# Expert-index selection in the PEER router: axis order and operand widths of the one-hot lookup

A Trainium2 kernel in Tile, reviewed for correctness before it was run.

## The reference

~~~python
import math
import jax, jax.numpy as jnp
from jax import lax
import numpy as np
D_MODEL = 1024
BATCH = 1
SEQ = 256
DEPTH = 2
HEAD_DIM = 64
A_HEADS = 6
A_KV_HEADS = 2
B_HEADS = 6
C_HEADS = 4
C_KV_HEADS = 2
MIX_WIDTH = HEAD_DIM * (A_HEADS + B_HEADS + C_HEADS)
PROJ_WIDTHS = (A_HEADS * HEAD_DIM, A_KV_HEADS * HEAD_DIM, A_KV_HEADS * HEAD_DIM,
               B_HEADS * HEAD_DIM, B_HEADS * HEAD_DIM, B_HEADS * HEAD_DIM,
               C_HEADS * HEAD_DIM, C_KV_HEADS * HEAD_DIM, C_KV_HEADS * HEAD_DIM)
PROJ_WIDTH = sum(PROJ_WIDTHS)
ROPE_THETA = 10000.0
GRID_W = 64
Q_BLOCK = 128
DILATED_PATTERNS = ((128, 1), (512, 4), (2048, 16))
LOCAL_HALF_WINDOW = 128
LOCAL_BLOCK = 128
PEER_HEADS = 8
N_KEYS = 128
N_EXPERTS = N_KEYS * N_KEYS
PEER_TOPK = 16
PEER_DK = 128
PEER_CHUNK = 128
NORM_EPS = 1e-6
NEG_INF = -1e30
ATTN_SCALE = HEAD_DIM ** -0.5
kernel_name = "hybrid_parallel_heads_peer_encoder"
def _rms(x):
    xf = x.astype(jnp.float32)
    y = xf * lax.rsqrt(jnp.mean(xf * xf, axis=-1, keepdims=True) + NORM_EPS)
    return y.astype(x.dtype)
def rms_norm(x, g):
    return _rms(x) * g.astype(x.dtype)
def _inv_freq(dim):
    return ROPE_THETA ** (-jnp.arange(0, dim, 2, dtype=jnp.float32) / dim)
def _rope(x, ang):
    half = x.shape[-1] // 2
    c = jnp.cos(ang)[None, :, None, :].astype(x.dtype)
    s = jnp.sin(ang)[None, :, None, :].astype(x.dtype)
    x1, x2 = x[..., :half], x[..., half:]
    return jnp.concatenate([x1 * c - x2 * s, x1 * s + x2 * c], axis=-1)
def rope_1d(x):
    pos = jnp.arange(x.shape[1], dtype=jnp.float32)
    return _rope(x, pos[:, None] * _inv_freq(HEAD_DIM)[None, :])
def rope_axial(x):
    seq = x.shape[1]
    rows = seq // GRID_W
    row = jnp.repeat(jnp.arange(rows, dtype=jnp.float32), GRID_W)
    col = jnp.tile(jnp.arange(GRID_W, dtype=jnp.float32), rows)
    half = HEAD_DIM // 2
    f = _inv_freq(half)
    return jnp.concatenate([_rope(x[..., :half], row[:, None] * f[None, :]),
                            _rope(x[..., half:], col[:, None] * f[None, :])], axis=-1)
def full_gqa(q, k, v):
    bsz, seq, h, dh = q.shape
    kv = k.shape[2]
    g = h // kv
    nb = seq // Q_BLOCK
    qb = q.reshape(bsz, nb, Q_BLOCK, kv, g, dh).transpose(1, 0, 2, 3, 4, 5)
    def block(qi):
        s = jnp.einsum('bqkgd,bskd->bkgqs', qi, k).astype(jnp.float32) * ATTN_SCALE
        p = jax.nn.softmax(s, axis=-1)
        return jnp.einsum('bkgqs,bskd->bqkgd', p.astype(v.dtype), v)
    o = lax.map(block, qb)
    return o.transpose(1, 0, 2, 3, 4, 5).reshape(bsz, seq, h, dh)
def banded_attn(q, k, v, half_window, block, sink=None):
    n, length, h, dh = q.shape
    kv = k.shape[2]
    g = h // kv
    nb = -(-length // block)
    lp = nb * block
    pad = lp - length
    qp = jnp.pad(q, ((0, 0), (0, pad), (0, 0), (0, 0))).reshape(n, nb, block, kv, g, dh)
    def kv_blocks(t):
        tp = jnp.pad(t, ((0, 0), (block, pad + block), (0, 0), (0, 0))).reshape(n, nb + 2, block, kv, dh)
        return jnp.concatenate([tp[:, :-2], tp[:, 1:-1], tp[:, 2:]], axis=2)
    kb, vb = kv_blocks(k), kv_blocks(v)
    qi = jnp.arange(lp).reshape(nb, block)
    kj = (jnp.arange(nb)[:, None] - 1) * block + jnp.arange(3 * block)[None, :]
    mask = ((jnp.abs(qi[:, :, None] - kj[:, None, :]) <= half_window)
            & (kj[:, None, :] >= 0) & (kj[:, None, :] < length))
    s = jnp.einsum('nbqkgd,nbckd->nbkgqc', qp, kb).astype(jnp.float32) * ATTN_SCALE
    s = jnp.where(mask[None, :, None, None], s, NEG_INF)
    m = jnp.max(s, axis=-1)
    if sink is not None:
        sink_b = sink.astype(jnp.float32).reshape(1, 1, kv, g, 1)
        m = jnp.maximum(m, sink_b)
    p = jnp.exp(s - m[..., None])
    l = jnp.sum(p, axis=-1)
    if sink is not None:
        l = l + jnp.exp(sink_b - m)
    o = jnp.einsum('nbkgqc,nbckd->nbqkgd', p.astype(vb.dtype), vb).astype(jnp.float32)
    o = o / l.transpose(0, 1, 4, 2, 3)[..., None]
    lse = (m + jnp.log(l)).transpose(0, 1, 4, 2, 3).reshape(n, lp, h)
    o = o.reshape(n, lp, h, dh)
    return o[:, :length].astype(q.dtype), lse[:, :length]
def dilated_attn(q, k, v):
    bsz, seq, h, dh = q.shape
    outs, lses = [], []
    for window, r in DILATED_PATTERNS:
        length = seq // r
        half = window // (2 * r)
        def to_sub(t):
            return t.reshape(bsz, length, r, h, dh).transpose(0, 2, 1, 3, 4).reshape(bsz * r, length, h, dh)
        o, lse = banded_attn(to_sub(q), to_sub(k), to_sub(v), half, half)
        outs.append(o.reshape(bsz, r, length, h, dh).transpose(0, 2, 1, 3, 4).reshape(bsz, seq, h, dh))
        lses.append(lse.reshape(bsz, r, length, h).transpose(0, 2, 1, 3).reshape(bsz, seq, h))
    alpha = jax.nn.softmax(jnp.stack(lses, axis=0), axis=0)
    o = jnp.sum(alpha[..., None] * jnp.stack(outs, axis=0).astype(jnp.float32), axis=0)
    return o.astype(q.dtype)
def peer_ffn(h, wq, keys, u, v):
    bsz, seq, d = h.shape
    hc = h.reshape((bsz * seq) // PEER_CHUNK, PEER_CHUNK, d)
    def chunk(xc):
        q = (xc @ wq).reshape(PEER_CHUNK, PEER_HEADS, 2, PEER_DK // 2)
        s = jnp.einsum('chpd,hpnd->chpn', q, keys).astype(jnp.float32)
        sv, si = lax.top_k(s, PEER_TOPK)
        cand = sv[:, :, 0, :, None] + sv[:, :, 1, None, :]
        cidx = si[:, :, 0, :, None] * N_KEYS + si[:, :, 1, None, :]
        cand = cand.reshape(PEER_CHUNK, PEER_HEADS, PEER_TOPK * PEER_TOPK)
        cidx = cidx.reshape(PEER_CHUNK, PEER_HEADS, PEER_TOPK * PEER_TOPK)
        best, pos = lax.top_k(cand, PEER_TOPK)
        idx = jnp.take_along_axis(cidx, pos, axis=-1)
        gate = jax.nn.softmax(best, axis=-1)
        ue = jnp.take(u, idx, axis=0)
        act = jax.nn.gelu(jnp.einsum('cd,chkd->chk', xc, ue).astype(jnp.float32), approximate=False) * gate
        ve = jnp.take(v, idx, axis=0)
        return jnp.einsum('chk,chkd->cd', act.astype(xc.dtype), ve)
    return lax.map(chunk, hc).reshape(bsz, seq, d)
def setup_inputs(seed: int = 0) -> dict:
    key = jax.random.key(seed)
    ks = jax.random.split(key, 12)
    f32 = jnp.float32
    nrm = lambda k, shape: jax.random.normal(k, shape, dtype=f32)
    return {
        "x": nrm(ks[0], (BATCH, SEQ, D_MODEL)),
        "attn_norm": 1.0 + 0.02 * nrm(ks[1], (DEPTH, D_MODEL)),
        "w_in": nrm(ks[2], (DEPTH, D_MODEL, PROJ_WIDTH)) * D_MODEL ** -0.5,
        "qk_gain": 1.0 + 0.02 * nrm(ks[3], (DEPTH, 3, 2, HEAD_DIM)),
        "sink_logits": 0.5 * nrm(ks[4], (DEPTH, C_HEADS)),
        "out_norm": 1.0 + 0.02 * nrm(ks[5], (DEPTH, MIX_WIDTH)),
        "w_out": nrm(ks[6], (DEPTH, MIX_WIDTH, D_MODEL)) * MIX_WIDTH ** -0.5,
        "ffn_norm": 1.0 + 0.02 * nrm(ks[7], (DEPTH, D_MODEL)),
        "peer_wq": nrm(ks[8], (DEPTH, D_MODEL, PEER_HEADS * PEER_DK)) * D_MODEL ** -0.5,
        "peer_keys": nrm(ks[9], (DEPTH, PEER_HEADS, 2, N_KEYS, PEER_DK // 2)) * (PEER_DK // 2) ** -0.5,
        "peer_u": nrm(ks[10], (DEPTH, N_EXPERTS, D_MODEL)) * D_MODEL ** -0.5,
        "peer_v": nrm(ks[11], (DEPTH, N_EXPERTS, D_MODEL)) * PEER_HEADS ** -0.5,
    }
def reference(x, attn_norm, w_in, qk_gain, sink_logits, out_norm, w_out, ffn_norm,
              peer_wq, peer_keys, peer_u, peer_v):
    bsz, seq, _ = x.shape
    bounds = [int(b) for b in np.cumsum(PROJ_WIDTHS)[:-1]]
    def heads(t):
        return t.reshape(bsz, seq, -1, HEAD_DIM)
    for layer in range(DEPTH):
        h = rms_norm(x, attn_norm[layer])
        proj = jnp.einsum('bsd,dp->bsp', h, w_in[layer])
        qa, ka, va, qb, kb, vb, qc, kc, vc = jnp.split(proj, bounds, axis=-1)
        g = qk_gain[layer]
        qa = rope_axial(rms_norm(heads(qa), g[0, 0]))
        ka = rope_axial(rms_norm(heads(ka), g[0, 1]))
        oa = full_gqa(qa, ka, heads(va))
        qb = rope_1d(rms_norm(heads(qb), g[1, 0]))
        kb = rope_1d(rms_norm(heads(kb), g[1, 1]))
        ob = dilated_attn(qb, kb, heads(vb))
        qc = rope_1d(rms_norm(heads(qc), g[2, 0]))
        kc = rope_1d(rms_norm(heads(kc), g[2, 1]))
        oc, _ = banded_attn(qc, kc, heads(vc), LOCAL_HALF_WINDOW, LOCAL_BLOCK, sink_logits[layer])
        mix = jnp.concatenate([_rms(oa.reshape(bsz, seq, -1)),
                               _rms(ob.reshape(bsz, seq, -1)),
                               _rms(oc.reshape(bsz, seq, -1))], axis=-1) * out_norm[layer].astype(x.dtype)
        x = x + jnp.einsum('bsm,md->bsd', mix, w_out[layer])
        x = x + peer_ffn(rms_norm(x, ffn_norm[layer]), peer_wq[layer], peer_keys[layer],
                         peer_u[layer], peer_v[layer])
    return x
_drawn_inputs = setup_inputs
def setup_inputs(seed=0):
    import zlib
    import numpy as np
    out = dict(_drawn_inputs(seed))
    spreads = {}
    factors = {'sink_logits': 8.0}
    for name, (base, spread) in spreads.items():
        noise = np.random.default_rng([zlib.crc32(name.encode()), seed]).standard_normal(out[name].shape)
        drawn = base * np.exp(spread * noise) if base else spread * noise
        out[name] = __import__('jax').numpy.asarray(drawn.astype(out[name].dtype))
    for name, factor in factors.items():
        out[name] = (out[name] * factor).astype(out[name].dtype)
    return out
~~~

## The kernel before

This version passed the check below.

~~~python
import math
from contextlib import ExitStack
import concourse.bass as bass
import concourse.tile as tile
from concourse import mybir
from concourse._compat import with_exitstack
F32 = mybir.dt.float32
I32 = mybir.dt.int32
BF = mybir.dt.bfloat16
U32 = mybir.dt.uint32
AF = mybir.ActivationFunctionType
OP = mybir.AluOpType
AX = mybir.AxisListType
PSUM = bass.MemoryType.PSUM
NEG = -3.0e38
N8 = 16
N4 = 10
NPS = 6
DVE_SHARE = 1.05
PE_SHARE = 0.75
SAVED = 1.6
LEAD = 30
EPS = 1e-6
NKV = 1280
NK = 640
C_ID = 0
C_IO = 128
C_BB = 144
C_BC = 656
C_TAB = 1168
C_END = 1680
class Meter:
    def __init__(self, engine, base, column):
        self.engine, self.base, self.column, self.spent = engine, base, column, 0.0
    def __getattr__(self, name):
        f = getattr(self.engine, name)
        def issue(*args, **kw):
            n = 0
            for a in (*args, *kw.values()):
                shape = getattr(a, "shape", None)
                if shape is not None:
                    n = max(n, math.prod(shape[1:]))
            self.spent += self.base + self.column * n
            return f(*args, **kw)
        return issue
@with_exitstack
def tile_trunk(ctx: ExitStack, tc: tile.TileContext, x, wkv, wq_in, w_out, wq, keys, uv0, uv1,
               cons, qkg, sinks, gains, out):
    nc = tc.nc
    dve = Meter(nc.vector, 0.15, 1 / 960)
    pe = Meter(nc.tensor, 0.0, 4 / 2400)
    L = wkv.shape[0]
    ctx.enter_context(tc.manual_schedule())
    cp = ctx.enter_context(tc.tile_pool(name="cp", bufs=1))
    wp = ctx.enter_context(tc.tile_pool(name="wp", bufs=N8))
    t4 = ctx.enter_context(tc.tile_pool(name="t4", bufs=N4))
    sp = ctx.enter_context(tc.tile_pool(name="sp", bufs=2))
    pp = ctx.enter_context(tc.tile_pool(name="pp", bufs=NPS, space=PSUM))
    pa = ctx.enter_context(tc.tile_pool(name="pa", bufs=1, space=PSUM))
    def big(name):
        return t4.tile([128, 1024], F32, tag="t4", name=name)
    def slab(name):
        return wp.tile([128, 2048], F32, tag="w8", name=name)
    def bank(tag, name):
        return pa.tile([128, 512], F32, tag=tag, name=name)
    def ps(name):
        return pp.tile([128, 512], F32, tag="ps", name=name)
    X = cp.tile([128, 2, 1024], F32, name="X")
    CON = cp.tile([128, C_TAB - C_BB], F32, name="CON")
    CI = cp.tile([128, C_BB], F32, name="CI")
    ident = CI[:, C_ID:C_ID + 128]
    iota = CI[:, C_IO:C_IO + 16]
    biasB = CON[:, 0:512].rearrange("p (b k) -> p b k", b=2)
    biasC = CON[:, 512:1024].rearrange("p (b k) -> p b k", b=2)
    iox = cp.tile([128, 16, 16], BF, name="iox")
    ones = cp.tile([128, 1], F32, name="ones")
    dve.memset(ones, 1.0)
    KT = cp.tile([128, 5, 256], F32, name="KT")
    V = cp.tile([128, 2, NK], F32, name="V")
    KEYS = cp.tile([128, 8, 128], F32, name="KEYS")
    GA = cp.tile([128, 24], F32, name="GA")
    SK = cp.tile([128, 4], F32, name="SK")
    QT = cp.tile([128, 8, 128], F32, name="QT")
    WKV, WQI, WO, WQ = {}, {}, {}, {}
    def load(src, dst, l, name, tiles, parts=1):
        for i in tiles:
            t = slab(f"{name}{l}_{i}")
            for z in range(parts):
                cs = slice(z * (2048 // parts), (z + 1) * (2048 // parts))
                nc.sync.dma_start(t[:, cs], src[l, i, :, cs])
            dst.setdefault(l, []).append(t)
    def w_kv(l, k, c0, n):
        if n == 256:
            return WKV[l][2].rearrange("p (k c) -> p k c", k=8)[:, k, :]
        i = (0 if c0 == 0 else 3) + k // 4
        return WKV[l][i].rearrange("p (k c) -> p k c", k=4)[:, k % 4, :]
    def w_qi(l, k, c):
        return WQI[l][2 * c + k // 4].rearrange("p (k c) -> p k c", k=4)[:, k % 4, :]
    def w_o(l, m, z):
        return WO[l][m // 2].rearrange("p (m c) -> p m c", m=2)[:, m % 2, z * 512:(z + 1) * 512]
    def w_q(l, k, h):
        return WQ[l][h // 2].rearrange("p (k c) -> p k c", k=8)[:, k, (h % 2) * 128:(h % 2) * 128 + 128]
    QG, TAB, RT = {}, {}, {}
    def load_small(l):
        if l:
            nc.sync.dma_start(GA, gains[l])
        g = QG[l] = big(f"qkg{l}")
        nc.sync.dma_start(g[:, :768], qkg[l].partition_broadcast(128))
        t = big(f"tab{l}")
        nc.sync.dma_start(t[:, :512], cons[:, C_TAB:])
        TAB[l] = t[:, :512].rearrange("p (b t d) -> p b t d", b=2, t=4)
    def load_late(l):
        nc.sync.dma_start(KEYS, keys[l])
        nc.sync.dma_start(SK, sinks[l].partition_broadcast(128))
    def rope_tables(l):
        gv = QG[l][:, :768].rearrange("p (w s d) -> p w s d", w=2, s=6)
        for b in range(2):
            t = big(f"rt{l}{b}")
            r = RT[l, b] = t[:, :768].rearrange("p (w s d) -> p w s d", w=2, s=6)
            for m in range(3):
                for w in range(2):
                    t = 2 * (m > 0) + w
                    dve.tensor_tensor(
                        out=r[:, w, 2 * m:2 * m + 2, :], in0=gv[:, w, 2 * m:2 * m + 2, :],
                        in1=TAB[l][:, b, t:t + 1, :].to_broadcast([128, 2, 64]), op=OP.mult)
                    dve.tensor_scalar(r[:, w, 2 * m, :], r[:, w, 2 * m, :], 0.125, None, OP.mult)
                    yield 0
    room = [NPS]
    def take(n):
        while room[0] < n:
            yield 1
        room[0] -= n
    def give(n):
        room[0] += n
    def rsqrt(a, n, name, tag="rs_r"):
        t = sp.tile([128, n], I32, tag="rs_i", name=f"{name}_i")
        w = sp.tile([128, n], F32, tag="rs_w", name=f"{name}_w")
        h = sp.tile([128, n], F32, tag="rs_h", name=f"{name}_h")
        r = sp.tile([128, n], F32, tag=tag, name=f"{name}_r")
        dve.tensor_scalar(t, a.bitcast(I32), 1, None, OP.logical_shift_right)
        dve.tensor_scalar(h, a, -0.5, None, OP.mult)
        dve.tensor_scalar(t, t, -1.0, float(0x5F3759DF), OP.mult, OP.add)
        src = t.bitcast(F32)
        for _ in range(3):
            if n == 1:
                dve.scalar_tensor_tensor(out=w, in0=src, scalar=h[:, 0:1], in1=src, op0=OP.mult, op1=OP.mult)
            else:
                dve.tensor_tensor(out=w, in0=src, in1=src, op=OP.mult)
                dve.tensor_tensor(out=w, in0=w, in1=h, op=OP.mult)
            dve.scalar_tensor_tensor(out=r, in0=w, scalar=1.5, in1=src, op0=OP.add, op1=OP.mult)
            src = r
        return r
    def rms_of(src, name, tag="rs_r"):
        sq = big(f"{name}_sq")
        ss = sp.tile([128, 2], F32, tag="ss", name=f"{name}_ss")
        for z in range(2):
            nc.scalar.activation(sq[:, z * 512:(z + 1) * 512], src[:, z * 512:(z + 1) * 512], AF.Square,
                                 scale=1.0 / 32, accum_out=ss[:, z:z + 1])
        yield 1
        dve.tensor_scalar(ss[:, 0:1], ss[:, 0:1], ss[:, 1:2], EPS, OP.add, OP.add)
        return rsqrt(ss[:, 0:1], 1, name, tag)
    def transposes(src, n, dst_evac, name):
        for j0 in range(0, n, 4):
            m = min(4, n - j0)
            yield from take(1)
            p = ps(f"{name}_{j0}")
            for j in range(m):
                pe.transpose(p[:, j * 128:(j + 1) * 128],
                                    src[:, (j0 + j) * 128:(j0 + j + 1) * 128], ident)
            yield 2
            give(1)
            dst_evac(j0, m, p[:, :m * 128].rearrange("p (j t) -> p j t", t=128))
    HT = {}
    RH = {}
    def norm_h(l, b):
        h = big(f"hT{l}{b}")
        HT[l, b] = h.rearrange("p (k t) -> p k t", k=8)
        def ev(j0, m, p):
            dve.tensor_tensor(out=HT[l, b][:, j0:j0 + m, :], in0=p,
                                    in1=GA[:, j0:j0 + m].unsqueeze(2).to_broadcast([128, m, 128]),
                                    op=OP.mult)
        yield from transposes(X[:, b, :], 8, ev, f"hTp{l}{b}")
        RH[l, b] = yield from rms_of(X[:, b, :], f"h{l}{b}", f"rh{b}")
        yield 0
    def qk_rope(raw, h0, nh, groups, rt, name):
        cs = slice(h0 * 64, (h0 + nh) * 64)
        rawv = raw[:, cs].rearrange("p (h d) -> p h d", d=64)
        t1 = big(f"{name}_t1")
        t2 = big(f"{name}_t2")
        a1 = t1[:, :nh * 64].rearrange("p (h d) -> p h d", d=64)
        a2 = t2[:, :nh * 64].rearrange("p (h d) -> p h d", d=64)
        nc.scalar.activation(t1[:, :nh * 64], raw[:, cs], AF.Square, scale=0.125)
        ss = sp.tile([128, nh], F32, tag="qss", name=f"{name}_ss")
        yield 1
        dve.tensor_reduce(out=ss, in_=a1, axis=AX.X, op=OP.add)
        dve.tensor_scalar(ss, ss, EPS, None, OP.add)
        yield 0
        r = rsqrt(ss, nh, f"{name}_r")
        yield 0
        dve.tensor_tensor(out=rawv, in0=rawv, in1=r.unsqueeze(2).to_broadcast([128, nh, 64]),
                                op=OP.mult)
        yield 0
        for f, n, s in groups:
            dve.tensor_tensor(out=a1[:, f:f + n, :], in0=rawv[:, f:f + n, :],
                                    in1=rt[:, 0, s:s + 1, :].to_broadcast([128, n, 64]), op=OP.mult)
            q = 2 if s < 2 else 1
            e = 32 // q
            for c in range(q):
                for z in range(2):
                    o = c * 32 + z * e
                    i = c * 32 + (1 - z) * e
                    dve.tensor_tensor(out=a2[:, f:f + n, o:o + e], in0=rawv[:, f:f + n, i:i + e],
                                            in1=rt[:, 1, s:s + 1, o:o + e].to_broadcast([128, n, e]),
                                            op=OP.mult)
            yield 0
        dve.tensor_tensor(out=rawv, in0=a1, in1=a2, op=OP.add)
    KRAW = {}
    KCH = ((0, 512), (512, 256), (768, 512))
    def proj_kv(l, b, pieces=KCH):
        if (l, b) not in KRAW:
            KRAW[l, b] = big(f"kraw{l}{b}")
        raw = KRAW[l, b]
        for c0, n in pieces:
            yield from take(1)
            p = ps(f"pkv{l}{b}{c0}")
            for k in range(8):
                pe.matmul(p[:, :n], HT[l, b][:, k, :], w_kv(l, k, c0, n), start=(k == 0), stop=(k == 7))
                if k % 2 == 1:
                    yield int(k == 7)
            r = RH[l, b][:, 0:1]
            give(1)
            if c0 == 0:
                nc.scalar.activation(raw[:, :512], p, AF.Copy, scale=r)
                yield from qk_rope(raw, 0, 8, ((0, 2, 1), (2, 6, 3)), RT[l, b], f"kr{l}{b}")
            elif c0 == 512:
                nc.scalar.activation(raw[:, 512:640], p[:, :128], AF.Copy, scale=r)
                nc.scalar.activation(V[:, b, :128], p[:, 128:256], AF.Copy, scale=r)
                yield from qk_rope(raw, 8, 2, ((0, 2, 5),), RT[l, b], f"ks{l}{b}")
            else:
                nc.scalar.activation(V[:, b, 128:], p, AF.Copy, scale=r)
            yield 0
    def keys_t(l, b, j0, j1):
        yield from take(1)
        p = ps(f"kT{l}{b}{j0}")[:, :(j1 - j0) * 128]
        for j in range(j0, j1):
            pe.transpose(p[:, (j - j0) * 128:(j - j0 + 1) * 128],
                                KRAW[l, b][:, j * 128:(j + 1) * 128], ident)
        yield 1
        give(1)
        nc.scalar.activation(KT[:, j0:j1, b * 128:(b + 1) * 128], p.rearrange("p (j t) -> p j t", t=128), AF.Copy)
    QRAW = {}
    def proj_q(l, b):
        raw = QRAW[l, b] = big(f"qraw{l}{b}")
        for c in range(2):
            yield from take(1)
            p = ps(f"pq{l}{b}{c}")
            for k in range(8):
                pe.matmul(p, HT[l, b][:, k, :], w_qi(l, k, c),
                                 start=(k == 0), stop=(k == 7))
                yield int(k == 7)
            give(1)
            nc.scalar.activation(raw[:, c * 512:(c + 1) * 512], p, AF.Copy, scale=RH[l, b][:, 0:1])
    def rope_q(l, b):
        raw = QRAW[l, b]
        yield from qk_rope(raw, 0, 16, ((0, 6, 0), (6, 6, 2), (12, 4, 4)), RT[l, b], f"qr{l}{b}")
        yield 0
    def queries_t(l, b):
        raw = QRAW[l, b]
        for j0 in (0, 4):
            yield from take(1)
            p = ps(f"qT{l}{b}{j0}")
            for j in range(4):
                pe.transpose(p[:, j * 128:(j + 1) * 128], raw[:, (j0 + j) * 128:(j0 + j + 1) * 128], ident)
            yield 1
            give(1)
            nc.scalar.activation(QT[:, j0:j0 + 4, :], p.rearrange("p (j t) -> p j t", t=128), AF.Copy)
    def pair_info(p):
        if p < 3:
            return 0, [(p + 3 * s, s) for s in range(2)]
        if p < 6:
            return 1, [(2 * (p - 3) + s, 2 + 2 * (p - 3) + s) for s in range(2)]
        return 2, [(p - 6 + 2 * s, 8 + s) for s in range(2)]
    KTILE = [0, 0, 0, 1, 2, 3, 4, 4]
    H2, H2T = {}, {}
    GROUPS = ((0, 3), (3, 6), (6, 8))
    RF = {}
    def attn(l, b, filler=None):
        idle = filler is not None
        if not idle:
            yield from take(2)
        mix = [(bank(f"acc{z}", f"mix{l}{b}{z}") if idle else ps(f"mix{l}{b}{z}")).rearrange("p (m q) -> p m q", m=4)
               for z in range(2)]
        mT = big(f"mT{l}{b}").rearrange("p (m q) -> p m q", m=8)
        sq = big(f"msq{l}{b}").rearrange("p (m q) -> p m q", m=8)
        SC, PR, PTT, SM, RAW, RM = {}, {}, {}, {}, {}, {}
        put = set()
        def scores(g):
            SC[g] = [ps(f"sc{l}{b}{g}{s}") for s in range(2)]
            for i in range(2):
                pr = 2 * g + i
                for s in range(2):
                    pe.matmul(SC[g][s][:, i * 256:(i + 1) * 256], QT[s * 64:(s + 1) * 64, pr, :],
                                     KT[s * 64:(s + 1) * 64, KTILE[pr], :], start=True, stop=True)
        def softmax(g):
            P = PR[g] = big(f"P{l}{b}{g}").rearrange("p (j k) -> p j k", j=4)
            m = sp.tile([128, 4], F32, tag="am", name=f"m{l}{b}{g}")
            nm = sp.tile([128, 4], F32, tag="anm", name=f"nm{l}{b}{g}")
            ls = sp.tile([128, 4], F32, tag="als", name=f"l{l}{b}{g}")
            src = {}
            for i in range(2):
                kind, _ = pair_info(2 * g + i)
                for s in range(2):
                    j = 2 * i + s
                    sv = SC[g][s][:, i * 256:(i + 1) * 256]
                    if kind == 0:
                        dve.tensor_reduce(out=m[:, j:j + 1], in_=sv, axis=AX.X, op=OP.max)
                        src[j] = sv
                    else:
                        bias = (biasB if kind == 1 else biasC)[:, b, :]
                        dve.tensor_tensor_reduce(out=P[:, j, :], in0=sv, in1=bias, scale=1.0,
                                                       scalar=NEG, op0=OP.add, op1=OP.max,
                                                       accum_out=m[:, j:j + 1])
                        src[j] = P[:, j, :]
            if g == 3:
                dve.tensor_tensor(out=m, in0=m, in1=SK, op=OP.max)
            dve.tensor_scalar(nm, m, -1.0, None, OP.mult)
            for j in range(4):
                nc.scalar.activation(P[:, j, :], src[j], AF.Exp, bias=nm[:, j:j + 1], scale=1.0,
                                     accum_out=ls[:, j:j + 1])
            es = None
            if g == 3:
                es = sp.tile([128, 4], F32, tag="aes", name=f"es{l}{b}")
                dve.tensor_tensor(out=es, in0=SK, in1=nm, op=OP.add)
                nc.scalar.activation(es, es, AF.Exp)
            SM[g] = ls, es
        def divide(g):
            P = PR[g]
            ls, es = SM[g]
            if es is not None:
                dve.tensor_tensor(out=ls, in0=ls, in1=es, op=OP.add)
            dve.reciprocal(ls, ls)
            if idle:
                dve.tensor_tensor(out=P, in0=P, in1=ls.unsqueeze(2).to_broadcast([128, 4, 256]), op=OP.mult)
            else:
                for j in range(4):
                    nc.scalar.activation(P[:, j, :], P[:, j, :], AF.Copy, scale=ls[:, j:j + 1])
        def values(g):
            P = PR[g]
            PT = big(f"PT{l}{b}{g}").rearrange("p (t j q) -> p t j q", t=2, j=4)
            for t in range(2):
                yield from take(1)
                p = ps(f"pt{l}{b}{g}{t}")
                for j in range(4):
                    pe.transpose(p[:, j * 128:(j + 1) * 128], P[:, j, t * 128:(t + 1) * 128], ident)
                yield 1
                give(1)
                nc.scalar.activation(PT[:, t, :, :], p.rearrange("p (j q) -> p j q", j=4), AF.Copy)
            PTT[g] = PT
        def pv(g):
            hds = []
            for i in range(2):
                kind, hd = pair_info(2 * g + i)
                hds += [(h % 2, 3 * kind + h // 2, vh, 2 * i + s) for s, (h, vh) in enumerate(hd)]
            lo = [a for a in hds if a[0] == 0]
            hi = [a for a in hds if a[0] == 1]
            for pair in zip(lo, hi):
                for t in range(2):
                    for o, mt, vh, j in pair:
                        pe.matmul(mix[mt // 4][o * 64:o * 64 + 64, mt % 4, :], V[:, t, vh * 64:(vh + 1) * 64],
                                         PTT[g][:, t, j, :], start=(t == 0), stop=(t == 1),
                                         skip_group_check=True)
        def leave(g):
            m0, m1 = GROUPS[g]
            for a, e in ((m0, min(m1, 4)), (max(m0, 4), m1)):
                if a >= e:
                    continue
                src = mix[a // 4][:, a % 4:a % 4 + e - a, :]
                dve.tensor_tensor(out=mT[:, a:e, :], in0=src,
                                        in1=GA[:, 8 + a:8 + e].unsqueeze(2).to_broadcast([128, e - a, 128]),
                                        op=OP.mult)
                nc.scalar.activation(sq[:, a:e, :], src, AF.Square)
        def norm_sum(g):
            m0, m1 = GROUPS[g]
            yield from take(1)
            t = ps(f"mss{l}{b}{g}")
            for m in range(m0, m1):
                pe.matmul(t[:, 0:1], sq[:, m, :], ones, start=(m == m0), stop=(m == m1 - 1))
            yield 2
            give(1)
            ss = sp.tile([128, 1], F32, tag="mss", name=f"mssb{l}{b}{g}")
            dve.tensor_scalar(ss, t[:, 0:1], 1.0 / (128 * (m1 - m0)), EPS, OP.mult, OP.add)
            RM[g] = rsqrt(ss, 1, f"mr{l}{b}{g}")
            yield 0
        def add(g, z, p):
            xs = X[:, b, z * 512:(z + 1) * 512]
            dve.scalar_tensor_tensor(out=xs, in0=p, scalar=RM[g][:, 0:1], in1=xs, op0=OP.mult, op1=OP.add)
        def product(g, z):
            m0, m1 = GROUPS[g]
            p = ps(f"wo{l}{b}{g}{z}")
            for m in range(m0, m1):
                pe.matmul(p, mT[:, m, :], w_o(l, m, z), start=(m == m0), stop=(m == m1 - 1))
            return p
        def project(g):
            yield from norm_sum(g)
            for z in range(2):
                yield from take(1)
                p = product(g, z)
                yield 2
                give(1)
                add(g, z, p)
                yield 0
        def front(g):
            while g > 1 and g - 2 not in put:
                yield 1
            yield from take(2)
            scores(g)
            yield 2
            give(2)
            softmax(g)
            yield 2
            divide(g)
            yield 1
            yield from values(g)
        def back():
            for g in range(4):
                while g not in PTT:
                    yield 1
                pv(g)
                put.add(g)
                yield 2
                if g:
                    leave(g - 1)
                    if g == 3:
                        give(2)
                    yield 1
                    yield from project(g - 1)
        def chain_idle():
            scores(0)
            softmax(0)
            scores(1)
            softmax(1)
            divide(0)
            steps(filler, 4)
            rest(keys_t(l, 1, 4, 5))
            rest(values(0))
            scores(2)
            divide(1)
            softmax(2)
            pv(0)
            rest(values(1))
            scores(3)
            divide(2)
            softmax(3)
            steps(filler, 1)
            pv(1)
            rest(values(2))
            leave(0)
            divide(3)
            steps(filler, 1)
            p0 = [product(0, z) for z in range(2)]
            rest(norm_sum(0))
            for z in range(2):
                add(0, z, p0[z])
            pv(2)
            rest(values(3))
            leave(1)
            steps(filler, 2)
            p1 = [product(1, 0)]
            rest(norm_sum(1))
            pv(3)
            leave(2)
            p1.append(product(1, 1))
            for z in range(2):
                add(1, z, p1[z])
            rest(norm_sum(2))
            for z in range(2):
                add(2, z, product(2, z))
        if idle:
            chain_idle()
        else:
            yield from side_by_side(*[front(g) for g in range(4)], back())
        h2t = big(f"h2T{l}{b}").rearrange("p (k t) -> p k t", k=8)
        H2T[l, b] = h2t
        def ev(j0, m, p):
            dve.tensor_tensor(out=h2t[:, j0:j0 + m, :], in0=p,
                                    in1=GA[:, 16 + j0:16 + j0 + m].unsqueeze(2).to_broadcast([128, m, 128]),
                                    op=OP.mult)
        yield from transposes(X[:, b, :], 8, ev, f"h2Tp{l}{b}")
        RF[l, b] = yield from rms_of(X[:, b, :], f"f{l}{b}", f"rf{b}")
        yield 0
    def mixer_in(l, b):
        h2 = H2[l, b] = big(f"h2{l}{b}")
        def ev(j0, m, p):
            nc.scalar.activation(h2[:, j0 * 128:(j0 + m) * 128].rearrange("p (j t) -> p j t", t=128), p, AF.Copy,
                                 scale=RF[l, b][:, 0:1])
        yield from transposes(H2T[l, b].rearrange("p k t -> p (k t)"), 8, ev, f"h2p{l}{b}")
    BEST, EF, EI, DOT, DONE, GATE = {}, {}, {}, {}, {}, {}
    def route_alloc(l, b):
        BEST[l, b] = sp.tile([128, 8, 16], F32, tag="best", name=f"best{l}{b}")
        EF[l, b] = sp.tile([128, 128], F32, tag="ef", name=f"ef{l}{b}", bufs=1)
        GATE[l, b] = sp.tile([128, 8, 16], F32, tag="gate", name=f"gate{l}{b}")
    def top16(*lists):
        for val, idx, src, scr in lists:
            dve.max(out=val[:, 0:8], in_=src)
        yield 0
        for val, idx, src, scr in lists:
            dve.match_replace(out=scr, in_to_replace=val[:, 0:8], in_values=src, imm_value=NEG)
        yield 0
        for val, idx, src, scr in lists:
            dve.max(out=val[:, 8:16], in_=scr)
        yield 0
        for val, idx, src, scr in lists:
            dve.max_index(out=idx[:, 0:8], in_max=val[:, 0:8], in_values=src)
        yield 0
        for val, idx, src, scr in lists:
            dve.max_index(out=idx[:, 8:16], in_max=val[:, 8:16], in_values=scr)
        yield 0
    SCORES, PICKED = {}, set()
    def route(l, b):
        return side_by_side(chain(*[key_scores(l, b, i) for i in range(len(HEADS))]),
                            chain(*[pick(l, b, i) for i in range(len(HEADS))]))
    def key_scores(l, b, i):
        h0, n = HEADS[i]
        nm = f"{l}{b}{h0}"
        while i > 1 and (l, b, i - 2) not in PICKED:
            yield 1
        yield from take(1)
        pq = ps(f"rq{nm}")
        for hh in range(n):
            h = h0 + hh
            for k in range(8):
                pe.matmul(pq[:, hh * 128:(hh + 1) * 128], w_q(l, k, h),
                                 H2T[l, b][:, k, :], start=(k == 0), stop=(k == 7))
            yield int(hh == n - 1)
        q2 = sp.tile([128, 256], F32, tag="q2", name=f"q2{nm}", bufs=1)
        give(1)
        nc.scalar.activation(q2[:, :n * 128], pq[:, :n * 128], AF.Copy)
        yield from take(2)
        sS = sp.tile([128, 2, 256], F32, tag="sS", name=f"sS{nm}", bufs=2)
        pk = [ps(f"rs{nm}{p}") for p in range(2)]
        for hh in range(n):
            for p in range(2):
                pe.matmul(pk[p][:, hh * 128:(hh + 1) * 128], q2[p * 64:(p + 1) * 64, hh * 128:(hh + 1) * 128],
                                 KEYS[p * 64:(p + 1) * 64, h0 + hh, :], start=True, stop=True)
        yield 1
        give(2)
        for p in range(2):
            nc.scalar.activation(sS[:, p, :n * 128], pk[p][:, :n * 128], AF.Copy, scale=RF[l, b][:, 0:1])
        SCORES[l, b, i] = sS
        yield 1
    def pick(l, b, i):
        h0, n = HEADS[i]
        nm = f"{l}{b}{h0}"
        while (l, b, i) not in SCORES:
            yield 1
        sS = SCORES[l, b, i]
        val = sp.tile([128, 2, 2, 16], F32, tag="rval", name=f"rv{nm}")[:, :, :n]
        idx = sp.tile([128, 2, 2, 16], U32, tag="ridx", name=f"ri{nm}")[:, :, :n]
        scr = sp.tile([128, 2, 128], F32, tag="rscr", name=f"rscr{nm}", bufs=1)
        pos = sp.tile([128, 2, 16], U32, tag="rpos", name=f"rpos{nm}")[:, :n]
        FX = {}
        for hh in range(n):
            yield from top16(*[(val[:, p, hh, :], idx[:, p, hh, :], sS[:, p, hh * 128:(hh + 1) * 128], scr[:, p, :])
                               for p in range(2)])
            FX[hh] = sp.tile([128, 2, 16, 16], BF, tag="fx", name=f"fx{nm}{hh}")
            for p in range(2):
                nc.scalar.activation(FX[hh][:, p], idx[:, p, hh, :].unsqueeze(2).to_broadcast([128, 16, 16]),
                                     AF.Copy, scale=128.0 if p == 0 else 1.0)
            c = sp.tile([128, 112], F32, tag="rc", name=f"rc{nm}{hh}")
            dve.tensor_tensor(out=c[:, :64].rearrange("p (a b) -> p a b", a=4),
                                    in0=val[:, 0, hh, 0:4].unsqueeze(2).to_broadcast([128, 4, 16]),
                                    in1=val[:, 1, hh, :].unsqueeze(1).to_broadcast([128, 4, 16]), op=OP.add)
            dve.tensor_tensor(out=c[:, 64:].rearrange("p (a b) -> p a b", a=12),
                                    in0=val[:, 0, hh, 4:16].unsqueeze(2).to_broadcast([128, 12, 4]),
                                    in1=val[:, 1, hh, 0:4].unsqueeze(1).to_broadcast([128, 12, 4]), op=OP.add)
            yield 0
            yield from top16((BEST[l, b][:, h0 + hh, :], pos[:, hh, :], c, scr[:, 0, :112]))
        ia = sp.tile([128, 2, 16], I32, tag="ia", name=f"ia{nm}")[:, :n]
        ib = sp.tile([128, 2, 16], I32, tag="ib", name=f"ib{nm}")[:, :n]
        aw = sp.tile([128, 2, 16], F32, tag="aw", name=f"aw{nm}")[:, :n]
        ab = sp.tile([128, 2, 2, 16], BF, tag="ab", name=f"ab{nm}")[:, :, :n]
        dve.tensor_scalar(ia, pos.bitcast(I32), 4, None, OP.logical_shift_right)
        dve.tensor_scalar(ib, pos, 48.0, -48.0, OP.max, OP.add)
        dve.tensor_scalar(ib, ib, 2, None, OP.logical_shift_right)
        yield 0
        dve.tensor_tensor(out=aw, in0=ia, in1=ib, op=OP.max)
        dve.tensor_copy(ab[:, 0], aw)
        t1 = sp.tile([128, 2, 16], F32, tag="rt1", name=f"rt1{nm}")[:, :n]
        dve.tensor_scalar(t1, aw, 4.0, 48.0, OP.mult, OP.add)
        dve.scalar_tensor_tensor(out=t1, in0=aw, scalar=16.0, in1=t1, op0=OP.mult, op1=OP.min)
        dve.tensor_tensor(out=ab[:, 1], in0=pos, in1=t1, op=OP.subtract)
        yield 0
        cs = slice(16 * h0, 16 * (h0 + n))
        for hh in range(n):
            eq = sp.tile([128, 2, 16, 16], BF, tag="eq", name=f"eq{nm}{hh}", bufs=1)
            dve.tensor_tensor(out=eq, in0=ab[:, :, hh, :].unsqueeze(2).to_broadcast([128, 2, 16, 16]),
                                    in1=iox.unsqueeze(1).to_broadcast([128, 2, 16, 16]), op=OP.is_equal)
            yield 0
            dve.tensor_tensor(out=eq, in0=eq, in1=FX[hh], op=OP.mult)
            yield 0
            dve.tensor_reduce(out=EF[l, b][:, 16 * (h0 + hh):16 * (h0 + hh) + 16],
                                    in_=eq.rearrange("p w x k -> p k (w x)"), axis=AX.X, op=OP.add)
            yield 0
        ei = sp.tile([128, 32], I32, tag="ei", name=f"ei{nm}", bufs=6)
        dve.tensor_copy(ei[:, :16 * n], EF[l, b][:, cs])
        for hh in range(n):
            EI[l, b, h0 + hh] = ei[:, 16 * hh:16 * hh + 16]
        DONE.setdefault((l, b), set()).update(range(h0, h0 + n))
        yield 0
        g = GATE[l, b][:, h0:h0 + n, :]
        best = BEST[l, b][:, h0:h0 + n, :]
        s = sp.tile([128, 2], F32, tag="gs", name=f"gs{nm}")[:, :n]
        dve.tensor_tensor(out=g, in0=best, in1=best[:, :, 0:1].to_broadcast([128, n, 16]), op=OP.subtract)
        nc.scalar.activation(g, g, AF.Exp)
        yield 1
        dve.tensor_reduce(out=s, in_=g, axis=AX.X, op=OP.add)
        dve.reciprocal(s, s)
        dve.tensor_tensor(out=g, in0=g, in1=s.unsqueeze(2).to_broadcast([128, n, 16]), op=OP.mult)
        GATED.setdefault((l, b), set()).update(range(h0, h0 + n))
        PICKED.add((l, b, i))
        yield 0
    GATED = {}
    ROW, ACC = {}, {}
    def fetch(l, b, s):
        t = ROW[l, b, s] = slab(f"uv{l}{b}{s}")
        nc.gpsimd.indirect_dma_start(out=t, out_offset=None, in_=uv_rows[l],
                                     in_offset=bass.IndirectOffsetOnAxis(ap=EI[l, b, s // 16][:, s % 16:s % 16 + 1], axis=0))
    def dots(l, b, s):
        t = ROW[l, b, s]
        nc.vector.scalar_tensor_tensor(out=t[:, :1024], in0=t[:, :1024], scalar=1.0, in1=H2[l, b], op0=OP.mult,
                                       op1=OP.mult, accum_out=DOT[l, b][:, s:s + 1])
    DG = {}
    def weigh(l, b, s):
        a = DOT[l, b][:, s:s + 1]
        nc.scalar.activation(a, a, AF.Gelu)
        nc.scalar.activation(a, a, AF.Copy, scale=GATE[l, b].rearrange("p h k -> p (h k)")[:, s:s + 1])
        d = DG[l, b, s] = sp.tile([128, 128], F32, tag="dg", name=f"dg{l}{b}{s}", bufs=4)
        nc.scalar.activation(d, ident, AF.Copy, scale=a)
    def gather_up(l, b, s):
        for h in range(2):
            nc.tensor.matmul(ACC[l, b][h], DG[l, b, s], ROW[l, b, s][:, 1024 + h * 512:1536 + h * 512],
                             start=(s == 0), stop=(s == 127), skip_group_check=True)
    def settle(l, b):
        for z in range(2):
            xs = X[:, b, z * 512:(z + 1) * 512]
            dve.tensor_tensor(out=xs, in0=xs, in1=ACC[l, b][z], op=OP.add)
            if l == L - 1:
                nc.sync.dma_start(out[b * 128:(b + 1) * 128, z * 512:(z + 1) * 512], xs)
    def open_block(l, b):
        DOT[l, b] = sp.tile([128, 128], F32, tag="dot", name=f"dot{l}{b}")
    uv_rows = (uv0, uv1)
    def chain(*gens):
        for g in gens:
            yield from g
    def once(f, *a):
        f(*a)
        yield 0
    def steps(gen, n):
        for _ in range(n):
            if next(gen, None) is None:
                return
    def rest(gen):
        for _ in gen:
            pass
    def side_by_side(*gens):
        due = {g: 0 for g in gens}
        now = 0
        while due:
            for g in list(due):
                while due.get(g, now + 1) <= now:
                    n = next(g, None)
                    if n is None:
                        del due[g]
                    else:
                        due[g] = now + n
                        if n == 0:
                            yield 0
            if due and min(due.values()) > now:
                now += 1
                yield 1
    class Lane:
        def __init__(self, *gens):
            self.gen, self.due, self.left, self.spent = chain(*gens), 0, True, 0.0
        def step(self, now=None):
            if not self.left or (now is not None and self.due > now):
                return False
            n = next(self.gen, None)
            self.left = n is not None
            if now is not None:
                self.due = now + (n or 0)
            return True
    def finish(*lanes, until=None):
        while any(x.left for x in lanes) and not (until and until()):
            for x in lanes:
                x.step()
    HEADS = ((0, 1), (1, 1), (2, 1), (3, 1), (4, 2), (6, 2))
    nc.sync.dma_start(X[:, 0, :], x[0:128, :])
    nc.sync.dma_start(CI, cons[:, :C_BB])
    nc.sync.dma_start(GA, gains[0])
    load(wkv, WKV, 0, "wkv", (0, 1), 2)
    nc.sync.dma_start(X[:, 1, :], x[128:256, :])
    load(wkv, WKV, 0, "wkv", (2,))
    load_small(0)
    load(wkv, WKV, 0, "wkv", (3, 4))
    load(wq_in, WQI, 0, "wqi", range(4))
    nc.sync.dma_start(CON, cons[:, C_BB:C_TAB])
    load_late(0)
    dve.tensor_copy(iox, iota.unsqueeze(2).to_broadcast([128, 16, 16]))
    rest(norm_h(0, 0))
    kv = proj_kv(0, 0)
    steps(kv, 4)
    rest(norm_h(0, 1))
    rest(rope_tables(0))
    rest(kv)
    rest(proj_q(0, 0))
    rest(rope_q(0, 0))
    rest(keys_t(0, 0, 0, 4))
    rest(keys_t(0, 0, 4, 5))
    for l in range(L):
        if l:
            rest(norm_h(l, 1))
        load(w_out, WO, l, "wo", range(4))
        rest(proj_kv(l, 1))
        if l == 0:
            rest(queries_t(0, 0))
        rest(keys_t(l, 1, 0, 4))
        pq1 = proj_q(l, 1)
        rest(attn(l, 0, pq1))
        load(wq, WQ, l, "wq", range(4))
        open_block(l, 0)
        route_alloc(l, 0)
        rq = Lane(route(l, 0))
        def routed():
            return sum(len(GATED.get((l, b), ())) for b in range(2))
        hm = mixer_in(l, 0)
        while 0 not in DONE.get((l, 0), ()):
            rq.step()
            steps(hm, 1)
            steps(pq1, 1)
        rest(hm)
        fetch(l, 0, 0)
        rest(pq1)
        finish(rq, until=lambda: routed() > 1)
        bg = Lane(rope_q(l, 1), queries_t(l, 1), attn(l, 1), mixer_in(l, 1))
        dq = pq = 0.0
        for n in range(256):
            b, s = n // 128, n % 128
            if s == 0:
                ACC[l, b] = [bank(f"acc{z}", f"acc{l}{b}{z}") for z in range(2)]
            dq, pq = min(dq + DVE_SHARE, SAVED), min(pq + PE_SHARE, SAVED)
            while dq > -0.5 and pq > -1.5:
                d, p = dve.spent, pe.spent
                late = routed() < min((n + LEAD) // 16 + 1, 16)
                lanes = (rq, bg) if late or rq.spent < bg.spent else (bg, rq)
                moved = next((x for x in lanes if (dq if x is rq else pq) > 0 and x.step(n)), None)
                if moved is None:
                    break
                d, p = dve.spent - d, pe.spent - p
                dq, pq = dq - d, pq - p
                moved.spent = max(moved.spent + d + p, max(rq.spent, bg.spent) - 4)
            if (l, 1) not in BEST and not (bg.left or rq.left) or n == 112 and (l, 1) not in BEST:
                finish(bg, rq)
                route_alloc(l, 1)
                open_block(l, 1)
                rq = Lane(route(l, 1))
            while routed() < min((n + 3) // 16 + 1, 16):
                if not rq.step():
                    bg.step()
            if n == 132 and l + 1 < L:
                finish(bg)
                load_small(l + 1)
                load(wkv, WKV, l + 1, "wkv", range(5))
                bg = Lane(rope_tables(l + 1), norm_h(l + 1, 0), proj_kv(l + 1, 0), keys_t(l + 1, 0, 0, 4),
                          keys_t(l + 1, 0, 4, 5), once(load, wq_in, WQI, l + 1, "wqi", range(4)),
                          once(load_late, l + 1), proj_q(l + 1, 0), rope_q(l + 1, 0), queries_t(l + 1, 0))
            if n:
                fetch(l, b, s)
            dots(l, b, s)
            if n == 129:
                settle(l, 0)
            weigh(l, b, s)
            gather_up(l, b, s)
        finish(bg)
        settle(l, 1)
def _constants():
    import numpy as np
    p = np.arange(128)
    con = np.zeros((128, C_END), np.float32)
    con[:, C_ID:C_ID + 128] = np.eye(128, dtype=np.float32)
    con[:, C_IO:C_IO + 16] = np.arange(16)
    k = np.arange(256)
    bB = np.zeros((128, 2, 256), np.float32)
    bC = np.zeros((128, 2, 256), np.float32)
    tab = np.zeros((128, 2, 4, 64), np.float32)
    e = np.arange(64)
    f64 = (10000.0 ** (-np.arange(0, 64, 2) / 64.0)).astype(np.float32)
    f32 = (10000.0 ** (-np.arange(0, 32, 2) / 32.0)).astype(np.float32)
    for b in range(2):
        q = (p + 128 * b)[:, None]
        d = np.abs(q - k[None, :])
        cnt = np.zeros((128, 256))
        for w, r in ((128, 1), (512, 4), (2048, 16)):
            half = w // (2 * r)
            cnt += (d % r == 0) & (d // r <= half)
        bB[:, b] = np.where(cnt > 0, np.log(np.maximum(cnt, 1)), -1e30)
        bC[:, b] = np.where(d <= 128, 0.0, -1e30)
        pos = (p + 128 * b).astype(np.float32)[:, None]
        row, col = np.floor(pos / 64), pos % 64
        angA = np.where(e[None, :] < 32, row, col).astype(np.float32) * f32[e % 16][None, :]
        ang1 = pos * f64[e % 32][None, :]
        sgA = np.where(e % 32 < 16, -1.0, 1.0)
        sg1 = np.where(e < 32, -1.0, 1.0)
        tab[:, b, 0] = np.cos(angA.astype(np.float64))
        tab[:, b, 1] = np.sin(angA.astype(np.float64)) * sgA
        tab[:, b, 2] = np.cos(ang1.astype(np.float64))
        tab[:, b, 3] = np.sin(ang1.astype(np.float64)) * sg1
    con[:, C_BB:C_BB + 512] = bB.reshape(128, 512)
    con[:, C_BC:C_BC + 512] = bC.reshape(128, 512)
    con[:, C_TAB:C_TAB + 512] = tab.reshape(128, 512)
    return con
def kernel(x, attn_norm, w_in, qk_gain, sink_logits, out_norm, w_out, ffn_norm, peer_wq, peer_keys,
           peer_u, peer_v):
    import numpy as np
    import concourse.bacc as _bacc
    from concourse.bass_utils import run_bass_kernel_spmd as _run
    A = [np.asarray(t) for t in (x, attn_norm, w_in, qk_gain, sink_logits, out_norm, w_out, ffn_norm,
                                 peer_wq, peer_keys, peer_u, peer_v)]
    x, attn_norm, w_in, qk_gain, sink_logits, out_norm, w_out, ffn_norm, peer_wq, peer_keys, peer_u, peer_v = A
    L = w_in.shape[0]
    b = np.cumsum([0, 384, 128, 128, 384, 384, 384, 256, 128, 128])
    qa, ka, va, qb, kb, vb, qc, kc, vc = [w_in[:, :, b[i]:b[i + 1]] for i in range(9)]
    def heads(t, order):
        s = t.reshape(L, 1024, -1, 64)[:, :, order]
        return s.reshape(L, 1024, -1)
    def slabs(t, w, n):
        t = t.reshape(L, 8 // n, n, 128, -1, w)
        return t.transpose(0, 4, 1, 3, 2, 5).reshape(L, -1, 128, 2048)
    wkv = np.concatenate([ka, kb, kc, va, vb, vc], axis=2)
    wkv = np.concatenate([slabs(wkv[:, :, :512], 512, 4), slabs(wkv[:, :, 512:768], 256, 8),
                          slabs(wkv[:, :, 768:], 512, 4)], axis=1)
    wqi = slabs(np.concatenate([heads(qa, [0, 3, 1, 4, 2, 5]), qb, heads(qc, [0, 2, 1, 3])], axis=2), 512, 4)
    uv = [np.concatenate([peer_u[l], peer_v[l]], axis=1) for l in range(2)]
    keys = peer_keys.transpose(0, 2, 4, 1, 3).reshape(L, 128, 8, 128)
    gains = np.concatenate([attn_norm.reshape(L, 8, 128).transpose(0, 2, 1),
                            out_norm.reshape(L, 8, 128).transpose(0, 2, 1),
                            ffn_norm.reshape(L, 8, 128).transpose(0, 2, 1)], axis=2)
    e = np.arange(64)
    swA, sw1 = e ^ 16, e ^ 32
    g = qk_gain.reshape(L, 6, 64)
    gs = np.concatenate([g[:, 0:2][:, :, swA], g[:, 2:][:, :, sw1]], axis=1)
    qkg = np.concatenate([g, gs], axis=1).reshape(L, 768)
    arrays = {
        "x": x.reshape(256, 1024), "wkv": wkv, "wqi": wqi, "w_out": slabs(w_out, 1024, 2),
        "wq": slabs(peer_wq, 256, 8), "keys": keys, "uv0": uv[0], "uv1": uv[1], "cons": _constants(), "qkg": qkg, "sinks": sink_logits[:, [0, 2, 1, 3]],
        "gains": gains,
    }
    nc = _bacc.Bacc("TRN2", target_bir_lowering=False, num_devices=1, dynamic_dma_scratch_size=4096)
    feeds, args = {}, []
    for name, a in arrays.items():
        a = np.ascontiguousarray(a)
        feeds[f"in_{name}_dram"] = a
        args.append(nc.dram_tensor(f"in_{name}_dram", a.shape, mybir.dt.from_np(a.dtype), kind="ExternalInput").ap())
    args.append(nc.dram_tensor("out_0_dram", (256, 1024), F32, kind="ExternalOutput").ap())
    with tile.TileContext(nc) as tc:
        tile_trunk(tc, *args)
    r = _run(nc, [feeds], core_ids=[0])
    return r.results[0]["out_0_dram"].reshape(1, 256, 1024)
~~~

## The change

The router turns each head's 16 winning candidate positions into expert numbers with a one-hot compare, a multiply by the key indices and a sum. The change puts the lookup axis innermost, so that `eq` is laid out as (k, w, x) instead of (w, x, k). The sum then reads contiguous bf16, and the iota row and the key-index table can be broadcast by access pattern rather than stored 16 times over. This shrinks `iox` and `FX` sixteenfold and shortens the ScalarE copies that fill `FX`.

~~~diff
--- before.py
+++ after.py
@@ -71,9 +71,9 @@
     ident = CI[:, C_ID:C_ID + 128]
     iota = CI[:, C_IO:C_IO + 16]
     biasB = CON[:, 0:512].rearrange("p (b k) -> p b k", b=2)
     biasC = CON[:, 512:1024].rearrange("p (b k) -> p b k", b=2)
-    iox = cp.tile([128, 16, 16], BF, name="iox")
+    iox = cp.tile([128, 16], BF, name="iox")
     ones = cp.tile([128, 1], F32, name="ones")
     dve.memset(ones, 1.0)
     KT = cp.tile([128, 5, 256], F32, name="KT")
     V = cp.tile([128, 2, NK], F32, name="V")
@@ -561,12 +561,11 @@
         FX = {}
         for hh in range(n):
             yield from top16(*[(val[:, p, hh, :], idx[:, p, hh, :], sS[:, p, hh * 128:(hh + 1) * 128], scr[:, p, :])
                                for p in range(2)])
-            FX[hh] = sp.tile([128, 2, 16, 16], BF, tag="fx", name=f"fx{nm}{hh}")
+            FX[hh] = sp.tile([128, 2, 16], BF, tag="fx", name=f"fx{nm}{hh}")
             for p in range(2):
-                nc.scalar.activation(FX[hh][:, p], idx[:, p, hh, :].unsqueeze(2).to_broadcast([128, 16, 16]),
-                                     AF.Copy, scale=128.0 if p == 0 else 1.0)
+                nc.scalar.activation(FX[hh][:, p], idx[:, p, hh, :], AF.Copy, scale=128.0 if p == 0 else 1.0)
             c = sp.tile([128, 112], F32, tag="rc", name=f"rc{nm}{hh}")
             dve.tensor_tensor(out=c[:, :64].rearrange("p (a b) -> p a b", a=4),
                                     in0=val[:, 0, hh, 0:4].unsqueeze(2).to_broadcast([128, 4, 16]),
                                     in1=val[:, 1, hh, :].unsqueeze(1).to_broadcast([128, 4, 16]), op=OP.add)
@@ -591,16 +590,16 @@
         dve.tensor_tensor(out=ab[:, 1], in0=pos, in1=t1, op=OP.subtract)
         yield 0
         cs = slice(16 * h0, 16 * (h0 + n))
         for hh in range(n):
-            eq = sp.tile([128, 2, 16, 16], BF, tag="eq", name=f"eq{nm}{hh}", bufs=1)
-            dve.tensor_tensor(out=eq, in0=ab[:, :, hh, :].unsqueeze(2).to_broadcast([128, 2, 16, 16]),
-                                    in1=iox.unsqueeze(1).to_broadcast([128, 2, 16, 16]), op=OP.is_equal)
+            eq = sp.tile([128, 16, 2, 16], BF, tag="eq", name=f"eq{nm}{hh}", bufs=1)
+            dve.tensor_tensor(out=eq, in0=ab[:, :, hh, :].rearrange("p w k -> p k w").unsqueeze(3).to_broadcast([128, 16, 2, 16]),
+                              in1=iox.unsqueeze(1).unsqueeze(1).to_broadcast([128, 16, 2, 16]), op=OP.is_equal)
             yield 0
-            dve.tensor_tensor(out=eq, in0=eq, in1=FX[hh], op=OP.mult)
+            dve.tensor_tensor(out=eq, in0=eq, in1=FX[hh].unsqueeze(1).to_broadcast([128, 16, 2, 16]), op=OP.mult)
             yield 0
             dve.tensor_reduce(out=EF[l, b][:, 16 * (h0 + hh):16 * (h0 + hh) + 16],
-                                    in_=eq.rearrange("p w x k -> p k (w x)"), axis=AX.X, op=OP.add)
+                              in_=eq.rearrange("p k w x -> p k (w x)"), axis=AX.X, op=OP.add)
             yield 0
         ei = sp.tile([128, 32], I32, tag="ei", name=f"ei{nm}", bufs=6)
         dve.tensor_copy(ei[:, :16 * n], EF[l, b][:, cs])
         for hh in range(n):
@@ -704,9 +703,9 @@
     load(wkv, WKV, 0, "wkv", (3, 4))
     load(wq_in, WQI, 0, "wqi", range(4))
     nc.sync.dma_start(CON, cons[:, C_BB:C_TAB])
     load_late(0)
-    dve.tensor_copy(iox, iota.unsqueeze(2).to_broadcast([128, 16, 16]))
+    dve.tensor_copy(iox, iota)
     rest(norm_h(0, 0))
     kv = proj_kv(0, 0)
     steps(kv, 4)
     rest(norm_h(0, 1))
~~~

## The check

The check is the build for the chip, then a run in the instruction-level simulator with its race detector on. The run must end, and the outputs must be finite and agree with the reference within bounds. The ways it can end:

A. it passes
B. a data race: two accesses to the same memory (SBUF, PSUM or DRAM) that nothing orders, a PSUM bank conflict among them
C. a semaphore race: a wait that different increments can meet, or an increment or clear that is not ordered with a wait and can change what the wait sees
D. deadlock or hang: instructions wait on each other for ever, whether the build finds the cycle, the simulator stops, or the run times out
E. NaN or inf turns up in an output or on the way
F. wrong values: finite, but they differ from the reference by more than the check allows
G. a read of memory that was never written or still holds another tile's data, or an access out of bounds
H. the build refuses the kernel: no space, an operand or instruction that the hardware rules do not allow, or a check of the builder such as low-precision accumulation
I. the chip stops the program with an error

## The review, before the run

The change touches three tiles (`iox`, `FX`, `eq`) and five instructions: one setup copy, one activation call, two `tensor_tensor` calls and one `tensor_reduce`. No PSUM tile, matmul, DMA or explicit semaphore is edited.

**Index algebra (least trusted place).** The three-dimensional broadcast views in the `is_equal` carry the most risk.
- `ab[:, :, hh, :]` is [128, 2, 16] with free steps 32 and 1, because `ab` is sliced from a [128, 2, 2, 16] tile. The w step is 32 for n = 1 and n = 2 alike.
- After `rearrange("p w k -> p k w").unsqueeze(3)` the view is (k step 1, w step 32, x step 0), with counts 16, 2, 16.
- `iox.unsqueeze(1).unsqueeze(1)` gives (k step 0, w step 0, x step 1) with value x.
- So `eq[k, w, x] = (ab[w, k] == x)`.
- `FX[hh].unsqueeze(1)` gives (k step 0, w step 16, x step 1), so the product is `FX[w, x]` where the compare holds.
- `eq.rearrange("p k w x -> p k (w x)")` merges steps 16 and 1 into one contiguous run of 32, and axis X sums it.
- The result for k is `FX[0, a_k] + FX[1, b_k]`, as before. Compare, multiply and reduce all use the new order consistently.

**Operand rules.** The old `is_equal` already used three free dimensions with a zero step (w, x step 0, k). The new one also has three, with the zero step innermost. Partitions still come from dim 0 alone and all operands start at partition 0. A zero innermost step only costs a VectorE fast mode. `unsqueeze` directly on a tile is already used in `ls.unsqueeze(2)`. Broadcasting two unit dims at once is the only new use.

**Numerics.** `FX` holds 128·i or i with i ≤ 127. Seven significant bits fit bf16, so 16256 is exact. `eq` holds 0 or 1, and each product is exact. The sum goes to the fp32 tile `EF` and has two non-zero terms, at most 16383. `iox` holds 0..15, exact in bf16. There is no low-precision accumulation, since `EF` is F32.

**Written before read.** Both halves of `FX[hh]` are written by `for p in range(2)`, 16 elements each, covering all 32. All 512 elements of `eq` are written by the compare before the in-place multiply. All 16 elements of `iox` are written by `dve.tensor_copy(iox, iota)`, and `iota` is 16 columns of `CI`, loaded earlier.

**Ordering and reuse.** `FX` is written on ScalarE and read on VectorE, an ordinary dependency that Tile tracks. Tag "fx" has 2 slots and at most two live tiles per pick (n ≤ 2), the same as before. "eq" has one slot and only VectorE touches it. The multiply runs in place with identical input and output patterns, so no element is overwritten before its own read.

**Instruction order.** `Meter` charges by the product of free sizes. `eq` operations were 512 and remain 512, and the reduce input is 16·32 = 512. The ScalarE copies are issued on unmetered `nc.scalar`. Only the setup copy falls from 256 to 16 columns, before the loop. The loop uses differences of `dve.spent`, so that 0.25 offset cancels except for rounding. The yields are unchanged, so the interleaving and slot order should be the same. A flipped near-tie would still be synchronised by Tile.

**Space.** `FX` falls from 1024 to 64 bytes per partition per slot and `iox` from 512 to 32. `eq` keeps 1024 bytes. Nothing grows.

**Downstream.** `EF[..., 16*(h0+hh) + k]` keeps its k order, matching `BEST` and `GATE`. Gathers and gates therefore stay paired.

Chances: A 94%, B 1%, C 0.5%, D 1%, E 0.5%, F 1%, G 0.5%, H 1.5%, I 0%.

Forecast: A.

## The result

The version passed the check. It also gave the right result on a Trainium2 chip.

## Which parts matter

Each of these was run through the same check:

- the change without its part at lines 75 to 75 (from `iox = cp.tile([128, 16, 16], BF, name="iox")`) of the kernel before: was refused by the build ("AssertionError: tensor_copy free size mismatch: AP[0] has 256 elements per partition, AP[1] has 16 elements per partition /   line 864, in kernel: tile_trunk(tc, *args) /   line 707, in tile_trunk: dve.tensor_copy(iox, iota)")
- the change without its part at lines 565 to 568 (from `FX[hh] = sp.tile([128, 2, 16, 16], BF, tag="fx", name=f"fx{nm}{hh}")`) of the kernel before: was refused by the build ("ValueError: Cannot broadcast to fewer dimensions /   line 654, in chain: yield from g /   line 671, in side_by_side: n = next(g, None)")
- the change without its part at lines 595 to 602 (from `eq = sp.tile([128, 2, 16, 16], BF, tag="eq", name=f"eq{nm}{hh}", bufs=`) of the kernel before: was refused by the build ("AssertionError: tensor_tensor free size mismatch: AP[0] has 512 elements per partition, AP[2] has 32 elements per partition /   line 670, in side_by_side: n = next(g, None) /   line 653, in chain: yield from g")

## Why

The change permutes the axes of a one-hot lookup, and every instruction in the lookup was moved to the new order. It holds because three patterns agree on what each axis means.

**Axis agreement.** `ab[:, :, hh, :]` has w step 32 and k step 1. After `.rearrange("p w k -> p k w").unsqueeze(3)` it reads (k, w, constant in x). `iox.unsqueeze(1).unsqueeze(1)` is constant in k and w and runs along x.

The compare therefore gives `eq[k, w, x] = (ab[w, k] == x)`. `FX[hh].unsqueeze(1)` supplies `FX[w, x]` for every k. `eq.rearrange("p k w x -> p k (w x)")` sums 32 contiguous elements per k. The result is `FX[0, a_k] + FX[1, b_k]`, the same sum as before.

**Small slips that sizes would not show.** The k and x axes both have 16 elements.
- Reducing over `"p x (k w)"` instead, which merges steps 32 and 16 into one run of 32 at step 16, would also give 16 outputs of 32 terms each, so the element counts would match. `EF` would then be indexed by x instead of by the chosen candidate, which is wrong (not run).
- `iox.unsqueeze(2).unsqueeze(2)` would compare against k instead of x, with the same counts (not run). The row numbers passed to `fetch` would be wrong.

**Numbers.** `FX` is bf16 and holds i or 128·i with i at most 127, which needs seven significant bits. The compare gives 0 or 1, so each product is exact. The sum goes to `EF`, which is F32, with two non-zero terms and a maximum of 16256 + 127 = 16383.

**Full writes.** `for p in range(2)` writes both 16-element halves of `FX[hh]`, now straight from `idx[:, p, hh, :]`. The compare writes all 512 elements of `eq` before the multiply reads them. `dve.tensor_copy(iox, iota)` writes all 16 elements of `iox` before the router runs.

**Ordering.** ScalarE writes `FX` and VectorE reads it. Both are ordinary tile accesses, so Tile places the wait, and the two "fx" slots cover n ≤ 2 heads. `eq` has `bufs=1`, but only VectorE touches it. The multiply uses one pattern for input and output, so no element is overwritten before its own read.

**Issue order.** `Meter` charges 512 elements for each of the `eq` instructions before and after. Only the setup copy falls, from 256 to 16 columns (0.25), before the loop. The loop uses differences of `dve.spent`, so its decisions should be the same except for rounding.

**What the runs with a part left out decide.** Each of the three parts tried is needed once the others are in, because the `eq` lines and the setup copy rely on the shapes of `iox` and `FX`.
- With the old `iox` tile, the copy has 256 elements against 16.
- With the old `FX`, the build reports "Cannot broadcast to fewer dimensions". This fits `FX[hh].unsqueeze(1)` having five dimensions and a four-dimension target.
- With the old `eq` lines, 512 elements meet 32. An unbroadcast `FX[hh]` has 2 × 16 = 32, which fits the multiply. The message does not name the line.

All three were refused by the build, so they show that the shapes depend on each other. They do not test the axis order. That rests on the algebra above and on the full version passing the check.

**Not settled.** No run shows whether the new layout is faster, or that the issue order is identical to the earlier version's. The change to the setup copy was not left out by itself.

## On a chip

A simulator pass alone would leave the chip's behaviour open, but the result states that this version also gave the right result on a Trainium2 chip. Its speed there is open: nothing shown times either version.

## The review in hindsight

The forecast was right. The deciding step was the index algebra: "So `eq[k, w, x] = (ab[w, k] == x)`", followed through the multiply and the reduce to `FX[0, a_k] + FX[1, b_k]`. It took the steps from the sliced `ab` tile (32 and 1) instead of assuming a compact tile. Following the meaning of each axis matters because k and x have equal sizes, so a mix-up between them need not show as a size error.

The exactness argument for bf16 and the check that both halves of `FX` are written closed the numeric and uninitialised-read doubts with lines of code.

One step is thinner than the rest. "A flipped near-tie would still be synchronised by Tile" answers a race. It does not answer a deadlock over slots, which depends on the order in which tiles are first written. The stronger ground was already in the same paragraph: the metered costs and the yields in the loop are unchanged, and the 0.25 offset cancels in differences except for rounding.

## What to carry to other kernels

When a layout change permutes axes, write the meaning of every axis for each producer and consumer, and take the steps from the real, possibly sliced, tile. The builder's size and broadcast checks refused mixtures of old and new shapes here, but a check on element counts cannot tell apart two axes of equal length, so those need the algebra. When a stored copy is replaced by a broadcast, check that the smaller tile is still written in full and that every reader now broadcasts it.
